# Last-layer gate and final-norm tail: sample tile woven with tile 0, a third output staging buffer, and tile 3's final scaling shared between engines

A Trainium2 kernel in raw Bass for eight cores, reviewed for correctness before it was run.

## The reference

~~~python
import jax, jax.numpy as jnp
from jax import lax
import numpy as np
D_MODEL = 1024
BATCH = 8
SEQ = 2048
DEPTH = 2
DEC_BATCH = 128
DEC_SEQ = 8
PAST_LEN = 16384
PAGE_SIZE = 128
MIX_WIDTH = D_MODEL
POOL_WIDTH = MIX_WIDTH // 2
CONV_WIDTH = MIX_WIDTH - POOL_WIDTH
POOL_WINDOWS = (2, 4, 8, 16)
N_POOL_GROUPS = len(POOL_WINDOWS)
POOL_GC = POOL_WIDTH // N_POOL_GROUPS
POOL_BUF = max(POOL_WINDOWS) - 1
CONV_K = 3
CONV_BUF = CONV_K - 1
N_CONV_HEADS = 8
D_FF = 4 * D_MODEL
PLE_DIM = 256
IN_COLS = POOL_WIDTH + 3 * CONV_WIDTH
EPS = 1e-6
kernel_name = "hybrid_pool_shortconv_decoder_step"
def rmsnorm(x, g):
    xf = x.astype(jnp.float32)
    y = xf * lax.rsqrt(jnp.mean(xf * xf, axis=-1, keepdims=True) + EPS)
    return (y * g.astype(jnp.float32)).astype(x.dtype)
def pool_mixer(u, buf, start, pool_w, pool_scale):
    T = u.shape[1]
    ext = jnp.concatenate([buf, u], axis=1)
    extf = ext.astype(jnp.float32)
    cs = jnp.concatenate([jnp.zeros_like(extf[:, :1]), jnp.cumsum(extf, axis=1)], axis=1)
    pos = start + jnp.arange(T)
    L = POOL_BUF
    outs = []
    for g, w in enumerate(POOL_WINDOWS):
        sl = slice(g * POOL_GC, (g + 1) * POOL_GC)
        win_sum = cs[:, L + 1:L + 1 + T, sl] - cs[:, L + 1 - w:L + 1 - w + T, sl]
        cnt = jnp.minimum(w, pos + 1).astype(jnp.float32)
        d = win_sum / cnt[None, :, None] - extf[:, L:, sl]
        outs.append(jnp.einsum('btc,cd->btd', d.astype(u.dtype), pool_w[g]))
    out = jnp.concatenate(outs, axis=-1) * pool_scale
    return out, ext[:, -L:]
def short_conv(v, buf, w, b):
    T = v.shape[1]
    ext = jnp.concatenate([buf, v], axis=1)
    z = b + sum(w[k] * ext[:, k:k + T] for k in range(CONV_K))
    return z, ext[:, -CONV_BUF:]
def trunk(x, p, pool_bufs, conv_bufs, start,
          norm_mix, w_in, pool_w, pool_scale, conv_w, conv_b, w_out,
          norm_mlp, w_up, w_down, norm_ple, w_ple_gate, w_ple_proj, norm_f):
    h = x
    new_pool, new_conv = [], []
    for i in range(DEPTH):
        a = rmsnorm(h, norm_mix[i])
        proj = jnp.einsum('btd,de->bte', a, w_in[i])
        u = proj[..., :POOL_WIDTH]
        bg = proj[..., POOL_WIDTH:POOL_WIDTH + CONV_WIDTH]
        cg = proj[..., POOL_WIDTH + CONV_WIDTH:POOL_WIDTH + 2 * CONV_WIDTH]
        v = proj[..., POOL_WIDTH + 2 * CONV_WIDTH:]
        y_pool, pb = pool_mixer(u, pool_bufs[i], start, pool_w[i], pool_scale[i])
        z, cb = short_conv(cg * v, conv_bufs[i], conv_w[i], conv_b[i])
        y_conv = bg * z
        mix = jnp.concatenate([y_pool, y_conv], axis=-1)
        h = h + jnp.einsum('btm,md->btd', mix, w_out[i])
        m = rmsnorm(h, norm_mlp[i])
        f = jax.nn.relu(jnp.einsum('btd,df->btf', m, w_up[i]))
        h = h + jnp.einsum('btf,fd->btd', f * f, w_down[i])
        gate = jax.nn.sigmoid(jnp.einsum('btd,de->bte', rmsnorm(h, norm_ple[i]), w_ple_gate[i]))
        h = h + gate * jnp.einsum('btq,qd->btd', p[i], w_ple_proj[i])
        new_pool.append(pb)
        new_conv.append(cb)
    return rmsnorm(h, norm_f), jnp.stack(new_pool), jnp.stack(new_conv)
def setup_inputs(seed: int = 0) -> dict:
    key = jax.random.key(seed)
    ks = jax.random.split(key, 24)
    n = lambda k, s, sc=1.0: jax.random.normal(k, s, jnp.float32) * sc
    return {
        "x_prompt": n(ks[0], (BATCH, SEQ, D_MODEL)),
        "x_sample": n(ks[1], (DEC_BATCH, DEC_SEQ, D_MODEL)),
        "state_pool": n(ks[2], (DEPTH, DEC_BATCH, POOL_BUF, POOL_WIDTH)),
        "state_conv": n(ks[3], (DEPTH, DEC_BATCH, CONV_BUF, CONV_WIDTH)),
        "p_prompt": n(ks[4], (DEPTH, BATCH, SEQ, PLE_DIM)),
        "p_sample": n(ks[5], (DEPTH, DEC_BATCH, DEC_SEQ, PLE_DIM)),
        "norm_mix": 1.0 + n(ks[6], (DEPTH, D_MODEL), 0.05),
        "w_in": n(ks[7], (DEPTH, D_MODEL, IN_COLS), D_MODEL ** -0.5),
        "pool_w": n(ks[8], (DEPTH, N_POOL_GROUPS, POOL_GC, POOL_GC), POOL_GC ** -0.5),
        "pool_scale": 1.0 + n(ks[9], (DEPTH, POOL_WIDTH), 0.1),
        "conv_w": n(ks[10], (DEPTH, CONV_K, CONV_WIDTH), CONV_K ** -0.5),
        "conv_b": n(ks[11], (DEPTH, CONV_WIDTH), 0.02),
        "w_out": n(ks[12], (DEPTH, MIX_WIDTH, D_MODEL), MIX_WIDTH ** -0.5),
        "norm_mlp": 1.0 + n(ks[13], (DEPTH, D_MODEL), 0.05),
        "w_up": n(ks[14], (DEPTH, D_MODEL, D_FF), D_MODEL ** -0.5),
        "w_down": n(ks[15], (DEPTH, D_FF, D_MODEL), D_FF ** -0.5),
        "norm_ple": 1.0 + n(ks[16], (DEPTH, D_MODEL), 0.05),
        "w_ple_gate": n(ks[17], (DEPTH, D_MODEL, D_MODEL), D_MODEL ** -0.5),
        "w_ple_proj": n(ks[18], (DEPTH, PLE_DIM, D_MODEL), PLE_DIM ** -0.5),
        "norm_f": 1.0 + n(ks[19], (D_MODEL,), 0.05),
    }
def reference(x_prompt, x_sample, state_pool, state_conv, p_prompt, p_sample,
              norm_mix, w_in, pool_w, pool_scale, conv_w, conv_b, w_out,
              norm_mlp, w_up, w_down, norm_ple, w_ple_gate, w_ple_proj, norm_f):
    weights = (norm_mix, w_in, pool_w, pool_scale, conv_w, conv_b, w_out,
               norm_mlp, w_up, w_down, norm_ple, w_ple_gate, w_ple_proj, norm_f)
    pool0 = jnp.zeros((DEPTH, x_prompt.shape[0], POOL_BUF, POOL_WIDTH), x_prompt.dtype)
    conv0 = jnp.zeros((DEPTH, x_prompt.shape[0], CONV_BUF, CONV_WIDTH), x_prompt.dtype)
    y_prompt, new_pool_prompt, new_conv_prompt = trunk(x_prompt, p_prompt, pool0, conv0, 0, *weights)
    y_sample, new_pool_sample, new_conv_sample = trunk(x_sample, p_sample, state_pool, state_conv, PAST_LEN, *weights)
    return (y_prompt, y_sample, new_pool_prompt, new_conv_prompt, new_pool_sample, new_conv_sample)
~~~

## The kernel before

This version passed the check below.

Parts that the change does not touch are left out, as marked.

~~~python
import numpy as np
from contextlib import ExitStack
import concourse.bass as bass
import concourse.mybir as mybir
from concourse.bass_utils import run_bass_kernel_spmd
F32 = mybir.dt.float32
BF16 = mybir.dt.bfloat16
AF = mybir.ActivationFunctionType
ALU = mybir.AluOpType
NCORES = 8
D = 1024
KT = 8
SEQ = 2048
NS = 128
NSEQ = 16
DSEQ = 8
DEPTH = 2
DFF = 4096
PLE = 256
EPS = 1e-6
POOL_BUF = 15
CONV_BUF = 2
HE = POOL_BUF + 1
ER = POOL_BUF + DSEQ
CR = CONV_BUF + DSEQ
TW = [512, 512, 512, 512, 128]
TOFF = [0, 512, 1024, 1536, 2048]
NTOK = SEQ + NS
NT = 5
SMP = 4
NSLOT = 9
V_NMIX, V_NMLP, V_NPLE, V_NF, V_PSC, V_CW, V_CB = 0, 16, 32, 48, 56, 64, 88
NVEC = 96
# ... lines 34 to 38 left out
class Buf:
    __slots__ = ("w", "r", "arena")
    def __init__(self, arena=False):
        self.w = {}
        self.r = {}
        self.arena = arena
def _merge(dst, src):
    for c, v in src.items():
        if dst.get(c, 0) < v:
            dst[c] = v
class Prog:
    ENGS = ["pe", "act", "dve", "pool", "sp"]
    def __init__(self):
# ... lines 52 to 56 left out
        self.arena_bufs = []
    def chan(self, name):
        c = Ch(name)
        self.chans.append(c)
# ... lines 61 to 65 left out
    def stage_barrier(self):
        for b in self.arena_bufs:
            _merge(self.barrier, b.w)
            _merge(self.barrier, b.r)
    def op(self, eng, fn, reads=(), writes=(), signal=True, chan=None):
        need = {}
        for b in reads:
# ... lines 73 to 81 left out
        for c, v in need.items():
            if eng == "pe" and c is pe_ch:
                continue
            if wd.get(c, 0) < v:
                waits.append((c, v))
                wd[c] = v
        if chan is not None:
# ... lines 89 to 91 left out
        else:
# ... lines 93 to 97 left out
            else:
                sig = None
        self.progs[eng].append((waits, fn, sig))
        for b in reads:
            _merge(b.r, tok)
# ... lines 103 to 130 left out
def build():
    nc = bass.Bass("TRN2", target_bir_lowering=False)
    dt_in = lambda name, shape: nc.dram_tensor(name, shape, F32, kind="ExternalInput").ap()
    dt_out = lambda name, shape: nc.dram_tensor(name, shape, F32, kind="ExternalOutput").ap()
# ... lines 135 to 153 left out
    P = Prog()
    A = Agenda()
    es = ExitStack()
    with es:
        sb = lambda name, shape, dt: es.enter_context(nc.sbuf_tensor(name, shape, dt))
        h = [sb(f"h{t}", [128, KT, TW[t]], F32) for t in range(NT)]
        xn = [sb(f"xn{t}", [128, KT, TW[t]], BF16) for t in range(NT)]
        fm_all = sb("fm", [128, KT * NTOK], BF16)
        fm = [fm_all[:, KT * TOFF[t]:KT * (TOFF[t] + TW[t])].rearrange("p (k n) -> p k n", k=KT) for t in range(NT)]
        ring = sb("ring", [128, NSLOT, KT * 256], BF16)
        pE = sb("pE", [128, 2176], F32)
# ... lines 165 to 167 left out
        EH = sb("EH", [128, 4, NSEQ * POOL_BUF], F32)
        CVH = sb("CVH", [128, DEPTH, 4, NSEQ * CONV_BUF], F32)
# ... lines 170 to 172 left out
        vec = sb("vec", [128, NVEC], F32)
        ones = sb("ones", [128, 128], BF16)
        invcnt = sb("invcnt", [128, 16], F32)
        pwb = sb("pwb", [128, 4, 128], BF16)
        sqs = sb("sqs", [128, KT, NS], BF16)
        arena = sb("arena", [128, 2600], F32)
        psum = [es.enter_context(nc.psum_tensor(f"ps{i}", [128, 512], F32)) for i in range(8)]
        af = lambda off, n: arena[:, off:off + n]
        E_T = [pE[:, i * 528:(i + 1) * 528] for i in range(4)]
        T_T = [af(0, 528), af(528, 528)]
        CV_T = [af(1056, 516), af(1572, 516)]
        Z_T = af(2088, 512)
        R_T = [af(0, 512), af(512, 512), af(1024, 512), af(1536, 512)]
        G_T = [af(0, 512), af(512, 512)]
        TMP_T = [af(1024, 512), af(1536, 512)]
        yt = [fm_all[:, i * 8192:(i + 1) * 8192].bitcast(F32).rearrange("p (k n) -> p k n", k=KT) for i in range(2)]
        hB = [[Buf() for _ in range(NT)] for _ in range(KT)]
        xnB = [[Buf() for _ in range(NT)] for _ in range(KT)]
        fmB = [[Buf() for _ in range(NT)] for _ in range(KT)]
        psB = [Buf() for _ in range(8)]
        slotB = [Buf() for _ in range(NSLOT)]
        lateB = [Buf() for _ in range(4)]
        by_col = [False] * NSLOT
        foldB = [Buf() for _ in range(4)]
        sqfB = [[Buf(), Buf()] for _ in range(3)]
        sqaB = [Buf() for _ in range(2)]
        sqf_free = [0, 1, 2]
        sq_bufs = [(sqf[:, i, :].bitcast(BF16)[:, j * 512:j * 512 + 512], sqfB[i][j:j + 1], i + 3 * j) for j in range(2) for i in range(3)]
        sq_bufs += [(fm[t][:, k, :], [fmB[k][t]], 6 + 2 * t + k) for t in (2, 3) for k in (2, 3)]
        sqsB = [Buf() for _ in range(KT)]
        EHB, vecB, onesB, invB, pwbB = [Buf() for _ in range(4)], Buf(), Buf(), Buf(), Buf()
        CVHB = [[Buf() for _ in range(4)] for _ in range(DEPTH)]
        carryEB = [Buf() for _ in range(4)]
        carryCVB = [Buf() for _ in range(4)]
        carrySB = [Buf() for _ in range(4)]
        EB = [P.abuf() for _ in range(4)]
        EhB = [P.abuf() for _ in range(4)]
        TB = [P.abuf() for _ in range(2)]
        CVB = [P.abuf() for _ in range(2)]
        CVhB = [P.abuf() for _ in range(2)]
        ZB = P.abuf()
        RB = [P.abuf() for _ in range(4)]
        GB = [P.abuf() for _ in range(2)]
        TMPB = [P.abuf() for _ in range(2)]
        pTB = P.abuf()
        ytB = [[Buf() for _ in range(KT)] for _ in range(2)]
        st = dict(bank=0, tmp=0, sq=0, sqa=0, norm=0, r=0, g=0, e=0, cv=0, x=0)
        reserved = set()
        def rot(key, n):
            i = st[key]
            st[key] = (i + 1) % n
            return i
        def next_bank():
            while True:
                b = rot("bank", 8)
                if b not in reserved:
                    return b
        ring_ch = [P.chan(f"ring{i}") for i in range(NSLOT)]
        late_ch = [P.chan(f"late{i}") for i in range(4)]
        x_ch = [P.chan(f"x{i}") for i in range(14)]
        misc_ch = [P.chan(f"mi{i}") for i in range(3)]
        eh_ch, pw_ch, p_ch = P.chan("eh"), P.chan("pw"), P.chan("p")
        st_ch = [P.chan(f"st{i}") for i in range(4)]
        y_ch = [P.chan(f"y{i}") for i in range(4)]
        def vcol(c):
            return vec[:, c:c + 1]
        wq = []
        for l in range(DEPTH):
            for half in range(2):
                wq += [w_in[l, part * 2 + half] for part in (0, 2, 3, 1)]
            wq += [w_out[l, i] for i in range(4)]
            for q in range(4):
                wq += [w_up[l, q * 4 + i] for i in range(4)] + [w_down[l, q * 4 + i] for i in range(4)]
            wq += [w_ple[l]] + [w_gate[l, i] for i in range(4)]
        ws = dict(issued=0, taken=0, free=[True] * NSLOT, slot={}, limit=4)
        w_in_at = {i for i, w in enumerate(wq) if w.shape[0] == 2}
        def first_blocks():
            for cc in range(2):
                for i in range(4):
                    o = slice(cc * KT * 128, (cc + 1) * KT * 128)
                    P.op("pool", lambda e, i=i, cc=cc, o=o: e.dma_start(out=ring[:, i, o], in_=wq[i][cc]),
                         reads=[hB[1][0]] if i + cc == 0 else [], writes=[lateB[i] if cc else slotB[i]], chan=(late_ch if cc else ring_ch)[i])
            for i in range(4):
                ws["slot"][i] = i
                ws["free"][i] = False
                by_col[i] = True
            ws["issued"] = 4
        def ws_pump():
            while ws["issued"] < min(ws["limit"], len(wq)) and any(ws["free"]):
                i = ws["issued"]
                s_ = ws["free"].index(True)
                ws["slot"][i] = s_
                by_col[s_] = i in w_in_at
                if by_col[s_]:
                    dst, src = ring[:, s_, :].rearrange("p (c n) -> p c n", c=2), wq[i].rearrange("c p n -> p c n")
                else:
                    dst, src = ring[:, s_, :], wq[i].rearrange("p a b -> p (a b)")
                P.op("pool", lambda e, dst=dst, src=src: e.dma_start(out=dst, in_=src),
                     writes=[slotB[s_]] + lateB[s_:s_ + 1], chan=ring_ch[s_])
                ws["free"][s_] = False
                ws["issued"] += 1
        def ws_more(limit):
            ws["limit"] = limit
            ws_pump()
        def ws_take():
            i = ws["taken"]
            ws["taken"] += 1
            assert i < ws["issued"], "weight block not yet issued"
            return ws["slot"][i]
        def ws_free(s_):
            ws["free"][s_] = True
            ws_pump()
        def wcol(s_, cc, k):
            o = (cc * KT + k) * 128 if by_col[s_] else k * 256 + cc * 128
            return ring[:, s_, o:o + 128]
        def mm(b, o, w, lhs, lB, rhs, rB, start, stop):
            P.op("pe", lambda e: e.matmul(psum[b][:, o:o + w], lhsT=lhs, rhs=rhs, start=start, stop=stop),
                 reads=lB + rB, writes=[psB[b]], signal=stop)
        held = set()
        xn_is = [None] * NT
        def sB(s_, cc):
            return [slotB[s_]] + (lateB[s_:s_ + 1] if cc else [])
        def proj(s_, cc, act, actB, t, want=None, also=(), part=None):
            assert want is None or xn_is[t] == want, "activations not yet normalized"
            lo, tw = part or (0, TW[t])
            b = next_bank()
            for k in range(KT):
                mm(b, 0, tw, wcol(s_, cc, k), sB(s_, cc) + list(also), act[t][:, k, lo:lo + tw], [actB[k][t]], k == 0, k == KT - 1)
            return b
        def step(t, n=KT, part=None):
            A.advance(n * ((part[1] if part else TW[t]) / 2400.0 + 0.0025))
        def load_x(t, parts=2, after=()):
            src = x_s if t == SMP else x_p[t]
            n = KT // parts
            for i in range(parts):
                ks = slice(i * n, i * n + n)
                P.op("sp", lambda e, src=src, t=t, ks=ks: e.dma_start(out=h[t][:, ks, :], in_=src[:, ks, :]),
                     reads=list(after), writes=[hB[k][t] for k in range(i * n, i * n + n)], chan=x_ch[rot("x", 14)])
        P.op("pool", lambda e: e.memset(ones[:], 1.0), writes=[onesB])
        P.op("act", lambda e: e.activation(out=sqs[:, 0, 0:1], in_=ones[:, 0:1], func=AF.Square), reads=[onesB], writes=[sqsB[0]])
        P.op("sp", lambda e: e.dma_start(out=vec[:], in_=vecs), writes=[vecB], chan=misc_ch[0])
        load_x(0, 4)
        for i in range(16):
            P.op("pool", lambda e, i=i: e.memset(invcnt[:, i:i + 1], 1.0 / (i + 1)), writes=[invB])
        first_blocks()
        load_x(SMP, 1, after=[slotB[3]])
        load_x(1, 4)
        P.op("sp", lambda e: e.dma_start(out=EH[:], in_=sp_in[0]), writes=EHB, chan=eh_ch)
        P.op("sp", lambda e: e.dma_start(out=CVH[:], in_=sc_in), writes=CVHB[0] + CVHB[1], chan=misc_ch[1])
        for t in range(2, 4):
            load_x(t)
        stage = fm_all[:, KT * TOFF[3] + 6 * 512:KT * TOFF[3] + 8 * 512].bitcast(F32)
        P.op("sp", lambda e: e.dma_start(out=stage, in_=pool_w[0].rearrange("p a b -> p (a b)")), writes=[fmB[6][3], fmB[7][3]], chan=pw_ch)
        class Norm:
            def __init__(self, t, gbase, dst, dstB, extra=(), gathered=False, part=None, head=None):
                self.t, self.gbase, self.dst, self.dstB, self.extra = t, gbase, dst, dstB, list(extra)
                self.lo, self.tw = part or (0, TW[t])
                self.head, self.waiting, self.rooted = head, [], False
                self.b = None
                self.done = 0
                self.gathered = gathered and t != SMP
            def square(self, k, eng="act"):
                t, lo, tw = self.t, self.lo, self.tw
                if t == SMP:
                    q = (sqs[:, k, :], [sqsB[k]], 20 + k)
                else:
                    q = self.buffer()
                assert q[2] not in held, "squares not yet summed"
                held.add(q[2])
                if eng == "act":
                    P.op("act", lambda e: e.activation(out=q[0][:, 0:tw], in_=h[t][:, k, lo:lo + tw], func=AF.Square),
                         reads=[hB[k][t]], writes=q[1])
                else:
                    P.op("dve", lambda e: e.tensor_tensor(out=q[0], in0=h[t][:, k, :], in1=h[t][:, k, :], op=ALU.mult),
                         reads=[hB[k][t]], writes=q[1])
                return q
            def buffer(self):
                if not self.gathered:
                    return sq_bufs[rot("sq", len(sq_bufs))]
                i = sqf_free.pop(0)
                return (sqf[:, i, :], sqfB[i], i)
            def gather(self, k, q):
                if k == 0:
                    self.acc = q
                    return None
                acc = self.acc
                o = acc
                if k == KT - 1:
                    i = rot("sqa", 2)
                    o = (sqa[:, i, :], [sqaB[i]], 30 + i)
                P.op("pool", lambda e: e.tensor_tensor(out=o[0], in0=acc[0], in1=q[0], op=ALU.add),
                     reads=acc[1] + q[1], writes=o[1])
                for z in [q] + ([acc] if k == KT - 1 else []):
                    held.discard(z[2])
                    sqf_free.append(z[2])
                return o
            def stat(self, q):
                tw = self.tw
                if self.b is None:
                    self.b = next_bank()
                    reserved.add(self.b)
                n = 1 if self.gathered else KT
                b, first, last = self.b, self.done == 0, self.done == n - 1
                held.discard(q[2])
                self.done += 1
                P.op("pe", lambda e: e.matmul(psum[b][:, 0:tw], lhsT=ones[:], rhs=q[0][:, 0:tw], start=first, stop=last),
                     reads=q[1] + [onesB], writes=[psB[b]])
                if last and self.head is None:
                    self.finish()
                return last
            def finish(self):
                self.ln()
                for n in self.waiting:
                    n.ln()
                self.exp()
                for n in self.waiting:
                    n.exp()
                self.rooted = True
            def ln(self):
                b, tw = self.b, self.tw
                P.op("act", lambda e: e.activation(out=psum[b][:, 0:tw], in_=psum[b][:, 0:tw], func=AF.Ln, scale=1.0 / D, bias=EPS),
                     reads=[psB[b]], writes=[psB[b]])
            def exp(self):
                b, tw = self.b, self.tw
                P.op("act", lambda e: e.activation(out=psum[b][:, 0:tw], in_=psum[b][:, 0:tw], func=AF.Exp, scale=-0.5),
                     reads=[psB[b]], writes=[psB[b]])
            def apply(self, k):
                t, lo, tw, b = self.t, self.lo, self.tw, self.b
                P.op("dve", lambda e: e.scalar_tensor_tensor(out=self.dst[:, k, lo:lo + tw], in0=h[t][:, k, lo:lo + tw], scalar=vcol(self.gbase + k),
                                                             in1=psum[b][:, 0:tw], op0=ALU.mult, op1=ALU.mult),
                     reads=[hB[k][t], psB[b], vecB], writes=[self.dstB[k]] + self.extra)
                if k == KT - 1:
                    A.after(9.0, lambda: reserved.discard(b))
                if k == KT - 1 and self.dst is xn[t]:
                    xn_is[t] = self.gbase
            def squares(self, lo=0, hi=KT):
                if lo == 0:
                    self.qs = []
                self.qs += [self.square(k) for k in range(lo, hi)]
            def sums(self, lo=0, hi=KT):
                for q in self.qs[lo:hi]:
                    self.stat(q)
            def applies(self):
                for k in range(KT):
                    self.apply(k)
            def whole(self, engs=("act", "dve"), fill=(0, 0, 0, 0)):
                for k in range(0, KT, 2):
                    qs = [self.square(k + i, engs[i]) for i in range(2)]
                    for q in qs:
                        self.stat(q)
                    warm(fill[k // 2])
                for k in range(KT):
                    self.apply(k)
            def follow(self, k, wait, lag, pace, then=None, gap=1.5, glag=8.7):
                def apply(i):
                    self.apply(i)
                    if i + 1 == KT and then is not None:
                        then()
                def square():
                    q = self.square(k)
                    if self.gathered:
                        A.after(0.3, lambda: add(q))
                    else:
                        A.after(lag, lambda: later(q))
                def add(q):
                    o = self.gather(k, q)
                    if k == KT - 1:
                        A.after(glag, lambda: later(o))
                def applies(gap):
                    for i in range(KT):
                        A.after(gap + i * pace, lambda i=i: apply(i))
                def later(q):
                    if self.stat(q):
                        if self.head is not None:
                            assert not self.head.rooted
                            self.head.waiting.append(self)
                            self.head_applies = applies
                            return
                        applies(gap)
                        for n in self.waiting:
                            n.head_applies(gap + KT * pace)
                A.after(wait, square)
        def to_xn(t, gbase, gathered=False):
            return Norm(t, gbase, xn[t], [xnB[k][t] for k in range(KT)], gathered=gathered)
        def warm(n):
            b = next_bank()
            for i in range(n):
                P.op("pe", lambda e: e.matmul(psum[b][:, 0:128], lhsT=ones[:], rhs=ones[:], start=True, stop=True),
                     reads=[onesB], writes=[psB[b]], signal=i == n - 1)
        def lead(slots, cc, t, order=None):
            banks = [next_bank() for _ in slots]
            for i, k in order or [(i, k) for k in range(KT) for i in range(len(slots))]:
                s_, b = slots[i], banks[i]
                mm(b, 0, TW[t], wcol(s_, cc, k), sB(s_, cc), xn[t][:, k, :], [xnB[k][t]], k == 0, k == KT - 1)
            return banks
        def arrival():
            order = []
            for k in range(KT):
                order += [(0, k), (1, k)]
                if k >= 2:
                    order += [(2, i) for i in (range(3) if k == 2 else [k])]
            return order + [(3, k) for k in range(KT)]
        def u_unit(l, s_, g, t, b=None):
            b_given = b
            smp = t == SMP
            tw = TW[t]
            i = rot("e", 4)
            E = E_T[i]
# ... lines 481 to 545 left out
        def conv_units(l, sc, sv, sbb, j, t, windows, b=None, b2=None, b3=None, defer=False):
# ... lines 547 to 550 left out
            CV = CV_T[i]
# ... lines 552 to 558 left out
            else:
                if t == 0:
                    P.op("pool", lambda e: e.memset(CV[:, 0:CONV_BUF], 0.0), writes=[CVhB[i]])
                else:
                    P.op("pool", lambda e: e.tensor_copy(out=CV[:, 0:CONV_BUF], in_=carryCV[:, j, :]), reads=[carryCVB[j]], writes=[CVhB[i]])
                n = CONV_BUF + tw
                tok = lambda T, o: T[:, o:o + tw]
                flat = lambda T: T
            if b is None:
                b = proj(sc, j % 2, xn, xnB, t, V_NMIX + l * 8)
            P.op("act", lambda e: e.activation(out=tok(CV, CONV_BUF), in_=flat(psum[b][:, 0:tw]), func=AF.Copy), reads=[psB[b]], writes=[CVB[i]])
            if b_given is None:
                step(t)
            if b2 is None:
                b2 = proj(sv, j % 2, xn, xnB, t, V_NMIX + l * 8)
            P.op("dve", lambda e: e.tensor_tensor(out=tok(CV, CONV_BUF), in0=tok(CV, CONV_BUF), in1=flat(psum[b2][:, 0:tw]), op=ALU.mult),
                 reads=[CVB[i], psB[b2]], writes=[CVB[i]])
            if smp:
                P.op("pool", lambda e: e.tensor_copy(out=hist, in_=cv3[:, :, DSEQ:CR]), reads=[CVB[i]], writes=[CVHB[l][j]])
            else:
                P.op("pool", lambda e: e.tensor_copy(out=carryCV[:, j, :], in_=CV[:, tw:tw + CONV_BUF]), reads=[CVB[i]], writes=[carryCVB[j]])
            m = n - CONV_BUF
            cw = V_CW + l * 12 + j
            def z_first():
                P.op("act", lambda e: e.activation(out=Z_T[:, 0:m], in_=CV[:, 2:n], func=AF.Identity, scale=vcol(cw + 8), bias=vcol(V_CB + l * 4 + j)),
                     reads=[CVB[i], CVhB[i], vecB], writes=[ZB])
            if not defer:
                z_first()
                windows()
            if b3 is None:
                step(t)
                b3 = proj(sbb, j % 2, xn, xnB, t)
                step(t)
            def z_rest():
                for o in (1, 0):
                    P.op("dve", lambda e, o=o: e.scalar_tensor_tensor(out=Z_T[:, 0:m], in0=CV[:, o:o + m], scalar=vcol(cw + 4 * o), in1=Z_T[:, 0:m],
                                                                      op0=ALU.mult, op1=ALU.add),
                         reads=[CVB[i], CVhB[i], vecB, ZB], writes=[ZB])
                P.op("dve", lambda e: e.tensor_tensor(out=flat(fm[t][:, 4 + j, :]), in0=tok(Z_T, 0), in1=flat(psum[b3][:, 0:tw]), op=ALU.mult),
                     reads=[ZB, psB[b3]], writes=[fmB[4 + j][t]])
            if defer:
                reserved.add(b3)
                return [z_first, windows, z_rest, lambda: reserved.discard(b3)]
            z_rest()
        def in_proj(l):
            for half in range(2):
                su, sc, sv, sb_ = [ws_take() for _ in range(4)]
                gs = [2 * half, 2 * half + 1]
                groups = [[0, SMP], [1], [2], [3]] if l == 0 else [[0], [1, SMP], [2], [3]]
                if l == 0 and half == 0:
                    groups = []
                    slots = (su, sc, sv, sb_)
                    warm(56)
                    to_xn(0, V_NMIX).whole(fill=(8, 8, 8, 30))
                    banks = lead(slots, 0, 0, arrival())
                    conv_units(l, sc, sv, sb_, 0, 0, u_unit(l, su, 0, 0, banks[0]), *banks[1:])
                    nm_s, nm = to_xn(SMP, V_NMIX), to_xn(1, V_NMIX)
                    def between(norm, win, squares):
                        if squares:
                            norm.sums()
                        norm.applies()
                        win()
                    u_unit(l, su, 1, 0)()
                    nm_s.squares()
                    conv_units(l, sc, sv, sb_, 1, 0, lambda: between(nm_s, lambda: None, True))
                    nm.squares(0, 4)
                    late = conv_units(l, sc, sv, sb_, 0, SMP, u_unit(l, su, 0, SMP), defer=True)
                    nm.squares(4, 8)
                    nm.sums(0, 4)
                    late += conv_units(l, sc, sv, sb_, 1, SMP, u_unit(l, su, 1, SMP), defer=True)
                    nm.sums(4, 8)
                    warm(24)
                    nm.applies()
                    for t in (1, 2, 3):
                        nm = to_xn(t + 1, V_NMIX) if t < 3 else None
                        if nm:
                            nm.squares()
                        banks = lead(slots, 0, t)
                        if t == 1:
# ... lines 638 to 642 left out
                        win = u_unit(l, su, 1, t)
                        if nm:
                            nm.sums()
                            conv_units(l, sc, sv, sb_, 1, t, lambda: between(nm, win, False))
                        else:
                            conv_units(l, sc, sv, sb_, 1, t, win)
# ... lines 649 to 678 left out
        def fold(l):
            so[:] = [ws_take() for _ in range(4)]
            def fold_mm(i):
                s_ = so[i]
                for gp in range(2):
# ... lines 684 to 688 left out
                    P.op("act", lambda e, b=b, gp=gp: e.activation(out=ring[:, s_, gp * 512:gp * 512 + 512], in_=psum[b][:], func=AF.Copy),
                         reads=[psB[b]], writes=[foldB[i]])
            for i in range(4):
                A.after(2.0 + 2.5 * i, lambda i=i: fold_mm(i))
        def res_unit(s_, cc, c, t, also=()):
            b = proj(s_, cc, fm, fmB, t, also=also)
            tw = TW[t]
            P.op("dve", lambda e: e.tensor_tensor(out=h[t][:, c, :], in0=h[t][:, c, :], in1=psum[b][:, 0:tw], op=ALU.add),
                 reads=[psB[b], hB[c][t]], writes=[hB[c][t]])
        def res_tiles(slots, gbase, folded, pace3=0.6):
            for grp in ([0, SMP], [1], [2], [3]):
                nms = [(t, to_xn(t, gbase, True)) for t in grp]
                for c in range(KT):
                    for t, nm in nms:
                        res_unit(slots[c // 2], c % 2, c, t, [foldB[c // 2]] if folded else [])
                        nm.follow(c, 0.0, 5.0, pace3 if t == 3 else 1.0)
                        step(t)
                    if grp == [3] and c % 2:
                        ws_free(slots[c // 2])
        def up_unit(l, s_, cc, c, t):
            b = proj(s_, cc, xn, xnB, t, V_NMLP + l * 8)
            tw = TW[t]
            i = rot("r", 4)
            P.op("act", lambda e: e.activation(out=R_T[i][:, 0:tw], in_=psum[b][:, 0:tw], func=AF.Relu), reads=[psB[b]], writes=[RB[i]])
            P.op("dve", lambda e: e.tensor_tensor(out=fm[t][:, c, :], in0=R_T[i][:, 0:tw], in1=R_T[i][:, 0:tw], op=ALU.mult),
                 reads=[RB[i]], writes=[fmB[c][t]])
            step(t)
        def gate_unit(l, s_, cc, sp_, c, t, part=None, on_pool=False):
            lo, tw = part or (0, TW[t])
            b1 = proj(s_, cc, xn, xnB, t, V_NPLE + l * 8, part=part)
            b2 = next_bank()
            for kk in range(2):
                mm(b2, 0, tw, ring[:, sp_, kk * D + c * 128:kk * D + c * 128 + 128], [slotB[sp_]],
                   pT[:, kk, TOFF[t] + lo:TOFF[t] + lo + tw], [pTB], kk == 0, kk == 1)
            i = rot("g", 2)
            P.op("act", lambda e: e.activation(out=G_T[i][:, 0:tw], in_=psum[b1][:, 0:tw], func=AF.Sigmoid), reads=[psB[b1]], writes=[GB[i]])
            if on_pool:
                j = rot("tmp", 2)
                tmp, tmpB, eng = TMP_T[j][:, 0:tw], TMPB[j], "pool"
            else:
                tmp, tmpB, eng = psum[b2][:, 0:tw], psB[b2], "dve"
            P.op("dve", lambda e: e.tensor_tensor(out=tmp, in0=G_T[i][:, 0:tw], in1=psum[b2][:, 0:tw], op=ALU.mult),
                 reads=[GB[i], psB[b2]], writes=[tmpB])
            P.op(eng, lambda e: e.tensor_tensor(out=h[t][:, c, lo:lo + tw], in0=h[t][:, c, lo:lo + tw], in1=tmp, op=ALU.add),
                 reads=[tmpB, hB[c][t]], writes=[hB[c][t]])
        def store_y(t):
            i = t % 2
            dst = y_s if t == SMP else y_p[t]
            tw = TW[t]
            for hf in range(2):
                ks = slice(hf * 4, hf * 4 + 4)
                P.op("sp", lambda e, ks=ks: e.dma_start(out=dst[:, ks, :], in_=yt[i][:, ks, 0:tw]),
                     reads=ytB[i][ks], chan=y_ch[2 * i + hf])
        def final_norm(t, head):
            return Norm(t, V_NF, yt[t % 2], ytB[t % 2], extra=[fmB[k][t2] for k in range(KT) for t2 in range(NT)] if t < 2 else (), gathered=t < 3)
        def gate_follow(nm, t, c, last):
            if not last:
                nm.follow(c, 3.0, 4.5, 0.9 if t == SMP else 2.4 if t == 3 else 2.0, gap=10.0 if t == 3 else 1.5)
            else:
                nm.follow(c, 3.0, 4.5, 0.9 if t in (3, SMP) else 2.0, lambda: store_y(t))
        for l in range(DEPTH):
            P.stage_barrier()
            in_proj(l)
            res_tiles(list(so), V_NMLP + l * 8, True)
            P.stage_barrier()
            P.op("pool", lambda e, l=l: e.dma_start(out=pT, in_=p_in[l]), writes=[pTB], chan=p_ch)
            for q in range(4):
                su = [ws_take() for _ in range(4)]
                if q == 0:
                    for wv in ([0, SMP, 1], [2], [3]):
                        for c in range(4):
                            for t in wv:
                                up_unit(l, su[c // 2], c % 2, c, t)
                    ws_free(su[0])
                    ws_free(su[1])
                    su = su[2:]
                for i, s_ in enumerate(su):
                    for cc in range(2):
                        for t in range(NT):
                            up_unit(l, s_, cc, 2 * i + cc + (4 if q == 0 else 0), t)
                    ws_free(s_)
                sd = [ws_take() for _ in range(4)]
                if q == 2 and l + 1 < DEPTH:
                    load_pool_w(l + 1)
                if q < 3:
                    for i, s_ in enumerate(sd):
                        for cc in range(2):
                            for t in range(NT):
                                res_unit(s_, cc, 2 * i + cc, t)
                                step(t)
                        ws_free(s_)
                else:
                    res_tiles(sd, V_NPLE + l * 8, False, 1.7)
            sp_ = ws_take()
            sg = [ws_take() for _ in range(4)]
            last = l == DEPTH - 1
            woven = [(0, c) for c in range(4)] + [u for c in range(4, KT) for u in ((SMP, 2 * c - 8), (SMP, 2 * c - 7), (0, c))]
            paired = [(0, c) for c in range(4)] + [u for c in range(4, KT) for u in ((SMP, 2 * c - 8), (SMP, 2 * c - 7), (0, c))]
            solo = lambda t: [(t, c) for c in range(KT)]
            for seq in [solo(t) for t in range(NT)] if last else [paired] + [solo(t) for t in (1, 2, 3)]:
                nms = {}
                for t in sorted(set(t for t, _ in seq)):
                    head = nms.get(0)
                    if last:
                        nms[t] = final_norm(t, head)
                    else:
                        nms[t] = Norm(t, V_NMIX + (l + 1) * 8, xn[t], [xnB[k][t] for k in range(KT)], gathered=True, head=head)
                for t, c in seq:
                    gate_unit(l, sg[c // 2], c % 2, sp_, c, t, None, t != SMP and c % 2 == 0)
                    gate_follow(nms[t], t, c, last)
                    step(t, 10)
                    if c % 2 and t == (SMP if last else 3):
                        ws_free(sg[c // 2])
            ws_free(sp_)
        A.drain()
        assert ws["taken"] == len(wq) and ws["issued"] == len(wq), (ws["taken"], ws["issued"], len(wq))
        final_waits = [(c, c.count) for c in st_ch + y_ch if c.count > 0]
        all_ch = list(P.engs.values()) + P.chans
        for c in all_ch:
            c.sem = es.enter_context(nc.semaphore(c.name))
        block = es.enter_context(nc.Block())
        def replay(name, e, tail=()):
            for waits, fn, sig in P.progs[name]:
                for c, v in waits:
                    e.wait_ge(c.sem, v)
                ins = fn(e)
                if sig is not None:
# ... lines 816 to 822 left out
        def _(e):
            replay("act", e)
        @block.vector
        def _(e):
            replay("dve", e)
        @block.gpsimd
        def _(e):
            replay("pool", e)
        @block.sync
        def _(e):
            replay("sp", e, tail=final_waits)
    return nc
_NC = None
def kernel(x_prompt, x_sample, state_pool, state_conv, p_prompt, p_sample,
# ... lines 837 to 840 left out
    if _NC is None:
        _NC = build()
# ... lines 843 to 870 left out
    R = res.results
# ... lines 872 to 881 left out
~~~

## The change

The change shortens the end of the kernel. The sample tile's gate work is woven into tile 0's in both layers, so tile 3 comes last, and the sample output is staged in tile 0's dead activation buffer so that it need not wait for `yt[0]`. For tile 3's final norm, ScalarE pre-multiplies rows 5 and 6 by the gain and copies the reciprocal root to SBUF, so GpSimd can produce those two rows while VectorE does the other six. Tile 3's output leaves in four smaller stores, and a dummy `Ln` is issued early, ahead of the last norm's root.

~~~diff
--- before.py
+++ after.py
@@ -185,8 +185,9 @@
         R_T = [af(0, 512), af(512, 512), af(1024, 512), af(1536, 512)]
         G_T = [af(0, 512), af(512, 512)]
         TMP_T = [af(1024, 512), af(1536, 512)]
         yt = [fm_all[:, i * 8192:(i + 1) * 8192].bitcast(F32).rearrange("p (k n) -> p k n", k=KT) for i in range(2)]
+        yt.append(xn[0][:, 0:4, :].rearrange("p k n -> p (k n)").bitcast(F32).rearrange("p (k n) -> p k n", k=KT))
         hB = [[Buf() for _ in range(NT)] for _ in range(KT)]
         xnB = [[Buf() for _ in range(NT)] for _ in range(KT)]
         fmB = [[Buf() for _ in range(NT)] for _ in range(KT)]
         psB = [Buf() for _ in range(8)]
@@ -214,9 +215,9 @@
         RB = [P.abuf() for _ in range(4)]
         GB = [P.abuf() for _ in range(2)]
         TMPB = [P.abuf() for _ in range(2)]
         pTB = P.abuf()
-        ytB = [[Buf() for _ in range(KT)] for _ in range(2)]
+        ytB = [[Buf() for _ in range(KT)] for _ in range(3)]
         st = dict(bank=0, tmp=0, sq=0, sqa=0, norm=0, r=0, g=0, e=0, cv=0, x=0)
         reserved = set()
         def rot(key, n):
             i = st[key]
@@ -232,9 +233,9 @@
         x_ch = [P.chan(f"x{i}") for i in range(14)]
         misc_ch = [P.chan(f"mi{i}") for i in range(3)]
         eh_ch, pw_ch, p_ch = P.chan("eh"), P.chan("pw"), P.chan("p")
         st_ch = [P.chan(f"st{i}") for i in range(4)]
-        y_ch = [P.chan(f"y{i}") for i in range(4)]
+        y_ch = [P.chan(f"y{i}") for i in range(10)]
         def vcol(c):
             return vec[:, c:c + 1]
         wq = []
         for l in range(DEPTH):
@@ -326,9 +327,9 @@
         class Norm:
             def __init__(self, t, gbase, dst, dstB, extra=(), gathered=False, part=None, head=None):
                 self.t, self.gbase, self.dst, self.dstB, self.extra = t, gbase, dst, dstB, list(extra)
                 self.lo, self.tw = part or (0, TW[t])
-                self.head, self.waiting, self.rooted = head, [], False
+                self.head, self.waiting, self.rooted, self.ending = head, [], False, False
                 self.b = None
                 self.done = 0
                 self.gathered = gathered and t != SMP
             def square(self, k, eng="act"):
@@ -395,9 +396,18 @@
             def exp(self):
                 b, tw = self.b, self.tw
                 P.op("act", lambda e: e.activation(out=psum[b][:, 0:tw], in_=psum[b][:, 0:tw], func=AF.Exp, scale=-0.5),
                      reads=[psB[b]], writes=[psB[b]])
+                if self.ending:
+                    P.op("act", lambda e: e.activation(out=Z_T, in_=psum[b][:], func=AF.Copy), reads=[psB[b]], writes=[ZB])
+                    self.share()
+            def share(self):
+                for k in (5, 6):
+                    P.op("pool", lambda e, k=k: e.tensor_tensor(out=self.dst[:, k, :], in0=h[3][:, k, :], in1=Z_T, op=ALU.mult),
+                         reads=[hB[k][3], ZB], writes=[self.dstB[k]])
             def apply(self, k):
+                if self.ending and k in (5, 6):
+                    return
                 t, lo, tw, b = self.t, self.lo, self.tw, self.b
                 P.op("dve", lambda e: e.scalar_tensor_tensor(out=self.dst[:, k, lo:lo + tw], in0=h[t][:, k, lo:lo + tw], scalar=vcol(self.gbase + k),
                                                              in1=psum[b][:, 0:tw], op0=ALU.mult, op1=ALU.mult),
                      reads=[hB[k][t], psB[b], vecB], writes=[self.dstB[k]] + self.extra)
@@ -429,8 +439,11 @@
                     if i + 1 == KT and then is not None:
                         then()
                 def square():
                     q = self.square(k)
+                    if self.ending and k in (5, 6):
+                        P.op("act", lambda e: e.activation(out=h[3][:, k, :], in_=h[3][:, k, :], func=AF.Identity, scale=vcol(self.gbase + k)),
+                             reads=[hB[k][3], vecB], writes=[hB[k][3]])
                     if self.gathered:
                         A.after(0.3, lambda: add(q))
                     else:
                         A.after(lag, lambda: later(q))
@@ -603,9 +616,9 @@
         def in_proj(l):
             for half in range(2):
                 su, sc, sv, sb_ = [ws_take() for _ in range(4)]
                 gs = [2 * half, 2 * half + 1]
-                groups = [[0, SMP], [1], [2], [3]] if l == 0 else [[0], [1, SMP], [2], [3]]
+                groups = [[0, SMP], [1], [2], [3]]
                 if l == 0 and half == 0:
                     groups = []
                     slots = (su, sc, sv, sb_)
                     warm(56)
@@ -731,22 +744,28 @@
                  reads=[GB[i], psB[b2]], writes=[tmpB])
             P.op(eng, lambda e: e.tensor_tensor(out=h[t][:, c, lo:lo + tw], in0=h[t][:, c, lo:lo + tw], in1=tmp, op=ALU.add),
                  reads=[tmpB, hB[c][t]], writes=[hB[c][t]])
         def store_y(t):
-            i = t % 2
+            i = 2 if t == SMP else t % 2
             dst = y_s if t == SMP else y_p[t]
-            tw = TW[t]
-            for hf in range(2):
-                ks = slice(hf * 4, hf * 4 + 4)
-                P.op("sp", lambda e, ks=ks: e.dma_start(out=dst[:, ks, :], in_=yt[i][:, ks, 0:tw]),
-                     reads=ytB[i][ks], chan=y_ch[2 * i + hf])
+            n = 2 if t == 3 else 4
+            for lo in range(0, KT, n):
+                ks = slice(lo, lo + n)
+                P.op("sp", lambda e, ks=ks: e.dma_start(out=dst[:, ks, :], in_=yt[i][:, ks, 0:TW[t]]),
+                     reads=ytB[i][ks], chan=y_ch[2 * t + lo // n])
         def final_norm(t, head):
-            return Norm(t, V_NF, yt[t % 2], ytB[t % 2], extra=[fmB[k][t2] for k in range(KT) for t2 in range(NT)] if t < 2 else (), gathered=t < 3)
+            i = 2 if t == SMP else t % 2
+            extra = [xnB[k][0] for k in range(KT)] if t == SMP else [fmB[k][t2] for k in range(KT) for t2 in range(NT)] if t < 2 else ()
+            nm = Norm(t, V_NF, yt[i], ytB[i], extra=extra, gathered=t < 3, head=head)
+            nm.ending = t == 3
+            return nm
         def gate_follow(nm, t, c, last):
             if not last:
-                nm.follow(c, 3.0, 4.5, 0.9 if t == SMP else 2.4 if t == 3 else 2.0, gap=10.0 if t == 3 else 1.5)
+                nm.follow(c, 3.0, 4.5, 0.9 if t == SMP else 2.0)
             else:
-                nm.follow(c, 3.0, 4.5, 0.9 if t in (3, SMP) else 2.0, lambda: store_y(t))
+                nm.follow(c, 3.0, 4.5, 0.5 if t == SMP else 1.0, lambda: store_y(t), glag=6.0)
+                if t == 3 and c == KT - 1:
+                    P.op("act", lambda e: e.activation(out=sqs[:, 0, 0:1], in_=ones[:, 0:1], func=AF.Ln), reads=[onesB], writes=[sqsB[0]])
         for l in range(DEPTH):
             P.stage_barrier()
             in_proj(l)
             res_tiles(list(so), V_NMLP + l * 8, True)
@@ -782,11 +801,11 @@
             sp_ = ws_take()
             sg = [ws_take() for _ in range(4)]
             last = l == DEPTH - 1
             woven = [(0, c) for c in range(4)] + [u for c in range(4, KT) for u in ((SMP, 2 * c - 8), (SMP, 2 * c - 7), (0, c))]
-            paired = [(0, c) for c in range(4)] + [u for c in range(4, KT) for u in ((SMP, 2 * c - 8), (SMP, 2 * c - 7), (0, c))]
+            paired = [(t, c) for c in range(KT) for t in (0, SMP)]
             solo = lambda t: [(t, c) for c in range(KT)]
-            for seq in [solo(t) for t in range(NT)] if last else [paired] + [solo(t) for t in (1, 2, 3)]:
+            for seq in ([woven] if last else [paired]) + [solo(t) for t in (1, 2, 3)]:
                 nms = {}
                 for t in sorted(set(t for t, _ in seq)):
                     head = nms.get(0)
                     if last:
@@ -796,9 +815,9 @@
                 for t, c in seq:
                     gate_unit(l, sg[c // 2], c % 2, sp_, c, t, None, t != SMP and c % 2 == 0)
                     gate_follow(nms[t], t, c, last)
                     step(t, 10)
-                    if c % 2 and t == (SMP if last else 3):
+                    if c % 2 and t == 3:
                         ws_free(sg[c // 2])
             ws_free(sp_)
         A.drain()
         assert ws["taken"] == len(wq) and ws["issued"] == len(wq), (ws["taken"], ws["issued"], len(wq))
~~~

## The check

The check is the build for the chip, then a run in the instruction-level simulator with its race detector on. The run must end, and the outputs must be finite and agree with the reference within bounds. The ways it can end:

A. it passes
B. a data race: two accesses to the same memory (SBUF, PSUM or DRAM) that nothing orders, a PSUM bank conflict among them
C. a semaphore race: a wait that different increments can meet, or an increment or clear that is not ordered with a wait and can change what the wait sees
D. deadlock or hang: instructions wait on each other for ever, whether the build finds the cycle, the simulator stops, or the run times out
E. NaN or inf turns up in an output or on the way
F. wrong values: finite, but they differ from the reference by more than the check allows
G. a read of memory that was never written or still holds another tile's data, or an access out of bounds
H. the build refuses the kernel: no space, an operand or instruction that the hardware rules do not allow, or a check of the builder such as low-precision accumulation
I. the chip stops the program with an error

## The review, before the run

**PSUM bank of tile 3's final norm (least trusted).** `exp` now adds `activation(out=Z_T, in_=psum[b][:], func=AF.Copy)`, which reads `psB[b]`. VectorE's `apply(k)` reads the same bank. Both wait only for the `Exp` write, because reads are not ordered against reads in `op`. They start together and overlap for roughly half a microsecond. No bytes change, so this is not a data race in the ordinary sense. However, the Trainium skill's PSUM page counts two engines reading one bank and quadrant at once as a collision on silicon. It fails here only if the detector counts read against read.

**Output channels.** `y_ch[2 * t + lo // n]` gives tile 3 channels 6, 7, 8 and 9, and the sample tile 8 and 9, so two channels carry two stores each. Nothing rewrites `yt[2]` after its store, so no instruction waits for 16 on channels 8 or 9. The only wait is `final_waits` at `c.count`, which is 32 and needs both stores. The sharing is untidy, but no wait can be met by the wrong increment.

**`yt[2]` over `xn[0]`.** Four rows of 512 bf16 are 1024 fp32 words, which is 8 × 128. The writes carry `extra=[xnB[k][0] ...]`, so they wait for tile 0's gate matmuls. All of those are emitted before tile 0's last sum triggers the applies. Nothing uses `xn[0]` afterwards.

**`Z_T` and `ZB`.** `Z_T` spans arena words 2088–2600. `R_T`, `G_T` and `TMP_T` end at 2048. Earlier conv users are ordered through `ZB`.

**Rows 5 and 6.** `square()` emits the square, then the in-place `Identity` scaling; `hB[k][3]` orders them, since self-waits are skipped only on PE. `share` reads `hB[k][3]` and `ZB`. `apply` returns early for the same rows, so each row has one writer. `share` is emitted inside `finish`, before `store_y`, and the stores read `ytB[1][ks]`. The product order (h·g)·r is unchanged.

**Squares over `yt[1]`.** Tile 3 is not gathered. After 32 earlier rotations of the ten buffers, `del sq_bufs[6:]` and `st["sq"] = 0` leave six buffers and index 0, so it uses 0 to 5, then 0 and 1. Indices 6–9, which lay in `fm[2]` and `fm[3]` on rows 1 and 5 of `yt[1]`, are gone by then. On the agenda clock, tile 1's store now comes about 17.8 after its last unit instead of 27.5. The new GpSimd write to row 5 follows every sum through Ln, Exp and Copy.

**Head and waiting norms.** `assert not self.head.rooted` needs the sample's last sum before tile 0's.
- Layer 0, `paired`: the sample sums at 2.16 + 7.5 = 9.66 after (0,7), against 12.0 for tile 0.
- Last layer, `woven`: the sample sums at 7.5 after (SMP,7), against 0.56 + 3.3 + 6.0 = 9.86.

Both hold. The `then` closure travels with `head_applies`, so `store_y(SMP)` still runs.

**Layer 1 groups `[0, SMP]` first.** The sample norm is emitted about 36 after (0,7). Three solo tiles take about 52, so the `xn_is` assertion holds.

**Other points.**
- Gathered buffers: tile 2's last add frees its slots at 3.3 and tile 3's first square comes at 5.16, so the `held` assertion is quiet.
- Dummy `Ln`: Ln(1) = 0 into `sqs`, ordered by `sqsB[0]`.
- Weight slots: tile 3 runs last in both layers, so `t == 3` is the correct release point.
- Deadlock: engines replay in emission order and wait only on earlier tokens, so no cycle appears.
- Uninitialised data: every row of `yt[1]` and `yt[2]` is written before its store.

Chances: A 0.58, B 0.26, C 0.07, D 0.01, E 0.01, F 0.03, G 0.01, H 0.03, I 0.00.

Forecast: A

## The result

The version failed with a data race.

~~~text
PsumBankConflict: PSUM bank conflict (core 0): DVE READ(ps2) and the earlier Activation READ(ps2) both use PSUM bank 2, partitions 0-31, and nothing orders them: the earlier instruction is Activation instruction #887 and engine DVE is only synchronized with Activation instructions through #886. Two engines may not access one 2048-byte PSUM bank within the same 32-partition quadrant at the same time, reads included and whether or not their bytes overlap (here partitions 0-127 on Activation and 0-127 on DVE): the bank is one single-ported RAM per partition and the hardware does not arbitrate. On trn2 the NEFF runs to completion and NRT reports TRAINIUM_NC_ERROR_TYPE_PSUM_COLLISION (NRT_EXEC_COMPLETED_WITH_ERR, code 1004), a colliding read can return corrupted data and a colliding Activation or DVE write is mostly dropped; measured for every pairing of a PE write, an Activation read or write and a DVE read or write in one block, clean across quadrants and across banks. Order the two with a semaphore wait, or put them on different banks. (neuron-cc's scheduler fences such pairs, in a pass concourse does not run; Tile serializes the accesses to each PSUM bank.)
Prior Instruction I-12348 : ACT Activation out=[dt.float32@arena_set+2088:[[2600, 128], [1, 512]]] in=[dt.float32@ps2_set:[[512, 128], [1, 512]], 0, 1, 0] func=ActivationFunctionType.Copy  update:S[act]++1
Current Instruction I-15607 : DVE TensorScalarPtr out=[dt.float32@fm_set+4096:[[8704, 128], [1, 512]]] in=[dt.float32@h3_set:[[4096, 128], [1, 512]], dt.float32@vec_set+48:[[96, 128], [1, 1]], dt.float32@ps2_set:[[512, 128], [1, 512]]] op0=AluOpType.mult reverse0=False op1=AluOpType.mult reverse1=False apply_transpose=False is_tensor_scalar_addr=False is_scalar_tensor_tensor=True is_tensor_tensor_scan=False negate_second_output=False  update:S[dve]++1
~~~

## The repair

A later version passed the same check. Against the failing version:

~~~diff
--- before.py
+++ after.py
@@ -389,29 +389,29 @@
                 for n in self.waiting:
                     n.exp()
                 self.rooted = True
             def ln(self):
                 b, tw = self.b, self.tw
                 P.op("act", lambda e: e.activation(out=psum[b][:, 0:tw], in_=psum[b][:, 0:tw], func=AF.Ln, scale=1.0 / D, bias=EPS),
                      reads=[psB[b]], writes=[psB[b]])
             def exp(self):
                 b, tw = self.b, self.tw
+                if self.ending:
+                    P.op("act", lambda e: e.activation(out=Z_T, in_=psum[b][:], func=AF.Exp, scale=-0.5), reads=[psB[b]], writes=[ZB])
+                    self.share()
                 P.op("act", lambda e: e.activation(out=psum[b][:, 0:tw], in_=psum[b][:, 0:tw], func=AF.Exp, scale=-0.5),
                      reads=[psB[b]], writes=[psB[b]])
-                if self.ending:
-                    P.op("act", lambda e: e.activation(out=Z_T, in_=psum[b][:], func=AF.Copy), reads=[psB[b]], writes=[ZB])
-                    self.share()
             def share(self):
-                for k in (5, 6):
+                for k in (4, 5, 6):
                     P.op("pool", lambda e, k=k: e.tensor_tensor(out=self.dst[:, k, :], in0=h[3][:, k, :], in1=Z_T, op=ALU.mult),
                          reads=[hB[k][3], ZB], writes=[self.dstB[k]])
             def apply(self, k):
-                if self.ending and k in (5, 6):
+                if self.ending and k in (4, 5, 6):
                     return
                 t, lo, tw, b = self.t, self.lo, self.tw, self.b
                 P.op("dve", lambda e: e.scalar_tensor_tensor(out=self.dst[:, k, lo:lo + tw], in0=h[t][:, k, lo:lo + tw], scalar=vcol(self.gbase + k),
                                                              in1=psum[b][:, 0:tw], op0=ALU.mult, op1=ALU.mult),
                      reads=[hB[k][t], psB[b], vecB], writes=[self.dstB[k]] + self.extra)
                 if k == KT - 1:
                     A.after(9.0, lambda: reserved.discard(b))
                 if k == KT - 1 and self.dst is xn[t]:
                     xn_is[t] = self.gbase
@@ -434,19 +434,19 @@
                 for k in range(KT):
                     self.apply(k)
             def follow(self, k, wait, lag, pace, then=None, gap=1.5, glag=8.7):
                 def apply(i):
                     self.apply(i)
                     if i + 1 == KT and then is not None:
                         then()
                 def square():
                     q = self.square(k)
-                    if self.ending and k in (5, 6):
+                    if self.ending and k in (4, 5, 6):
                         P.op("act", lambda e: e.activation(out=h[3][:, k, :], in_=h[3][:, k, :], func=AF.Identity, scale=vcol(self.gbase + k)),
                              reads=[hB[k][3], vecB], writes=[hB[k][3]])
                     if self.gathered:
                         A.after(0.3, lambda: add(q))
                     else:
                         A.after(lag, lambda: later(q))
                 def add(q):
                     o = self.gather(k, q)
                     if k == KT - 1:
@@ -807,19 +807,19 @@
             for seq in ([woven] if last else [paired]) + [solo(t) for t in (1, 2, 3)]:
                 nms = {}
                 for t in sorted(set(t for t, _ in seq)):
                     head = nms.get(0)
                     if last:
                         nms[t] = final_norm(t, head)
                     else:
                         nms[t] = Norm(t, V_NMIX + (l + 1) * 8, xn[t], [xnB[k][t] for k in range(KT)], gathered=True, head=head)
                 for t, c in seq:
-                    gate_unit(l, sg[c // 2], c % 2, sp_, c, t, None, t != SMP and c % 2 == 0)
+                    gate_unit(l, sg[c // 2], c % 2, sp_, c, t, None, t != SMP and c % 2 == 0 and not (last and t == 3 and c == 6))
                     gate_follow(nms[t], t, c, last)
                     step(t, 10)
                     if c % 2 and t == 3:
                         ws_free(sg[c // 2])
             ws_free(sp_)
         A.drain()
         assert ws["taken"] == len(wq) and ws["issued"] == len(wq), (ws["taken"], ws["issued"], len(wq))
         final_waits = [(c, c.count) for c in st_ch + y_ch if c.count > 0]
         all_ch = list(P.engs.values()) + P.chans
~~~

## Which parts matter

Each of these was run through the same check:

- only the part of the repair at lines 398 to 404 (from `P.op("act", lambda e: e.activation(out=psum[b][:, 0:tw], in_=psum[b][:`) of the failing version: passed the check
- only the part of the repair at lines 408 to 408 (from `if self.ending and k in (5, 6):`) of the failing version: failed with a data race, as before
- only the part of the repair at lines 443 to 443 (from `if self.ending and k in (5, 6):`) of the failing version: failed with a data race, as before
- only the part of the repair at lines 816 to 816 (from `gate_unit(l, sg[c // 2], c % 2, sp_, c, t, None, t != SMP and c % 2 ==`) of the failing version: failed with a data race, as before

## Why

The fault is the ACT Copy that the change adds to `exp` after the in-place Exp. For tile 3's final norm, `exp` first emits the in-place root: `out=psum[b][:, 0:tw], in_=psum[b][:, 0:tw], func=AF.Exp`, with `writes=[psB[b]]`. It then emits `activation(out=Z_T, in_=psum[b][:], func=AF.Copy)` with `reads=[psB[b]], writes=[ZB]`.

The Copy is therefore only a reader of the bank. VectorE's `apply` is also only a reader: `reads=[hB[k][t], psB[b], vecB]`. A read waits for the last writer recorded in `psB[b]`, and that writer is the Exp. Nothing makes a read wait for another engine's read. After the Exp's increment, ACT runs the Copy and DVE runs its first apply on the same bank, with no order between them.

The message matches this. Instruction I-12348 is the Copy from `ps2` to `arena_set+2088`, which is `Z_T`. Instruction I-15607 reads `h3`, `vec_set+48` and `ps2`, and writes `fm_set+4096`. `V_NF` is 48, and `yt[1]` starts at bf16 word 8192, which is fp32 word 4096. So it is tile 3's apply for `k` = 0. "DVE is only synchronized with Activation instructions through #886" names the Exp, which directly precedes Copy #887 in ACT's emission order. Both operands span partitions 0-127, so every quadrant is shared.

The repair reverses the two ACT instructions. `Z_T` is now computed straight from the Ln result by `out=Z_T, in_=psum[b][:], func=AF.Exp, scale=-0.5`, and the in-place Exp follows. ACT's last access to the bank is again the write that DVE waits for. ACT is in order and counts on one semaphore, so a wait that covers the in-place Exp also covers the read before it. This is a cure and does not merely silence the check: no ACT access to the bank is left to overlap the applies. `Z_T` receives the same function of the same input, so the values stay the same.

The runs of parts agree. Lines 398 to 404 alone pass. That part also widens `share` to rows (4, 5, 6) while `apply` still skips only 5 and 6, so row 4 is written twice. Both writes name `dstB[4]`, and VectorE's properly gained write comes later in emission order, so the result stays right.

Lines 408 and 443 belong to moving row 4 to GpSimd, and line 816 moves one gate addition from GpSimd to VectorE. Each alone fails with the race as before, so none of them alone removes the fault. A smaller form of the repair would be the reordering with `share` left at (5, 6); that exact form is not run.

The evidence does not settle what values the failing version would have produced in the simulator without the conflict check.

## On a chip

Yes, harm is to be expected where the two reads overlap in time, which their common wait on the Exp makes likely. The PSUM page of the Trainium skill reports a ScalarE read against a VectorE read on one bank and quadrant raising `PSUM_COLLISION` on every execute measured, with status 1004 and mostly wrong data in the colliding readers. The tool message gives the same error and code and says that a colliding read can return corrupted data, but no chip run of this kernel is shown.

## The review in hindsight

The review found the exact pair and the reason, "because reads are not ordered against reads in `op`", and placed it first as least trusted. It then chose A. The step that went wrong is "No bytes change, so this is not a data race in the ordinary sense", followed by "It fails here only if the detector counts read against read". That treats the conflict as a matter of bytes, and leaves the deciding question as a coin weighted at 0.26.

The skill page it cited describes a conflict over one bank and quadrant, reads against reads included, whether or not the bytes overlap. A detector that models that rule has to object to this pair.

The earlier version's pass gave no comfort. In its printed lines, a norm's bank goes from PE writes to ACT's in-place Ln and Exp, then to DVE reads, and each handover has a write to wait on. In `gate_unit`, ACT reads `psum[b1]` and DVE reads `psum[b2]`, which are different banks. The new Copy is the only printed place where ACT and DVE both read a bank after the same write. As far as the printed lines show, the pass therefore did not test whether such a pair is tolerated.

The other points checked, such as channel counts and the overlay of `yt[2]`, are consistent with the later pass.

## What to carry to other kernels

When a change adds a second reader to a PSUM bank, list every engine that reads it after the same write. A dependency tracker that orders only reads after writes and writes after reads leaves two readers on different engines free to collide. PSUM must be ordered by bank and quadrant, reads included. Here the cure was to place the extra read before the same engine's final write to the bank; with such a move, check that the read still gets the value it needs from the earlier contents and that the other engine's wait covers its completion.
